# A change to a kernel

A Trainium2 kernel in raw Bass. Each change is traced through the code before it is run; then its result is given, and at the end why.

## The inputs

From the reference program:

~~~python
D_MODEL = 1024
BATCH = 1
SEQ = 1024
DEPTH = 2
N_MIXERS = 2
N_CONV_LAYERS = (DEPTH + N_MIXERS - 1) // N_MIXERS
N_MLA_LAYERS = DEPTH // N_MIXERS
CONV_WIDTH = 3
N_HEADS = 8
Q_LORA_RANK = 384
KV_LORA_RANK = 256
QK_NOPE_DIM = 128
QK_ROPE_DIM = 64
QK_HEAD_DIM = QK_NOPE_DIM + QK_ROPE_DIM
V_HEAD_DIM = 128
LATENT_DIM = Q_LORA_RANK + KV_LORA_RANK + QK_ROPE_DIM
ROPE_THETA = 10000.0
Q_BLOCK = 128
N_GROUPS = 8
EXPERTS_PER_GROUP = 8
N_EXPERTS = N_GROUPS * EXPERTS_PER_GROUP
TOP_K = 2
D_FF_EXPERT = 384
MOE_BLOCK = 128
RMS_EPS = 1e-6
MAX_POS_OFFSET = 1024
kernel_name = 'hybrid_conv_mla_hier_moe_encoder'
_drawn_inputs = setup_inputs
def setup_inputs(seed: int = 0) -> dict:
    key = jax.random.key(seed)
    ks = iter(jax.random.split(key, 32))
    f32 = jnp.float32
    def w(shape, fan_in):
        return jax.random.normal(next(ks), shape, f32) * (fan_in ** -0.5)
    def gain(shape):
        return 1.0 + 0.02 * jax.random.normal(next(ks), shape, f32)
    x = jax.random.normal(next(ks), (BATCH, SEQ, D_MODEL), f32)
    offsets = jax.random.randint(next(ks), (BATCH, 1), 0, MAX_POS_OFFSET, dtype=jnp.int32)
    positions = offsets + jnp.arange(SEQ, dtype=jnp.int32)[None, :]
    nc, nm, L = N_CONV_LAYERS, N_MLA_LAYERS, DEPTH
    return {
        'x': x,
        'positions': positions,
        'conv_norm_w': gain((nc, D_MODEL)),
        'conv_w_in': w((nc, D_MODEL, 3 * D_MODEL), D_MODEL),
        'conv_k': w((nc, CONV_WIDTH, D_MODEL), CONV_WIDTH),
        'conv_w_out': w((nc, D_MODEL, D_MODEL), D_MODEL),
        'mla_norm_w': gain((nm, D_MODEL)),
        'mla_w_down': w((nm, D_MODEL, LATENT_DIM), D_MODEL),
        'mla_q_lat_norm': gain((nm, Q_LORA_RANK)),
        'mla_kv_lat_norm': gain((nm, KV_LORA_RANK)),
        'mla_w_q_up': w((nm, Q_LORA_RANK, N_HEADS * QK_HEAD_DIM), Q_LORA_RANK),
        'mla_w_kv_up': w((nm, KV_LORA_RANK, N_HEADS * (QK_NOPE_DIM + V_HEAD_DIM)), KV_LORA_RANK),
        'mla_q_head_norm': gain((nm, QK_HEAD_DIM)),
        'mla_k_head_norm': gain((nm, QK_HEAD_DIM)),
        'mla_w_out': w((nm, N_HEADS * V_HEAD_DIM, D_MODEL), N_HEADS * V_HEAD_DIM),
        'ffn_norm_w': gain((L, D_MODEL)),
        'router_w_group': w((L, D_MODEL, N_GROUPS), D_MODEL),
        'router_b_group': 0.01 * jax.random.normal(next(ks), (L, N_GROUPS), f32),
        'router_w_expert': w((L, D_MODEL, N_EXPERTS), D_MODEL),
        'router_b_expert': 0.01 * jax.random.normal(next(ks), (L, N_EXPERTS), f32),
        'exp_w_gate': w((L, N_EXPERTS, D_MODEL, D_FF_EXPERT), D_MODEL),
        'exp_w_up': w((L, N_EXPERTS, D_MODEL, D_FF_EXPERT), D_MODEL),
        'exp_w_down': w((L, N_EXPERTS, D_FF_EXPERT, D_MODEL), D_FF_EXPERT),
    }
def setup_inputs(seed=0):
    import zlib
    import numpy as np
    out = dict(_drawn_inputs(seed))
    spreads = {}
    factors = {'mla_norm_w': 8.0,
     'mla_q_lat_norm': 8.0,
     'mla_kv_lat_norm': 8.0,
     'mla_q_head_norm': 8.0,
     'mla_k_head_norm': 8.0,
     'router_b_group': 5.728,
     'router_b_expert': 4.174}
    for name, (base, spread) in spreads.items():
        noise = np.random.default_rng([zlib.crc32(name.encode()), seed]).standard_normal(out[name].shape)
        drawn = base * np.exp(spread * noise) if base else spread * noise
        out[name] = __import__('jax').numpy.asarray(drawn.astype(out[name].dtype))
    for name, factor in factors.items():
        out[name] = (out[name] * factor).astype(out[name].dtype)
    return out
~~~

## The kernel

This version passes the check below. Parts that the changes do not touch are left out, as marked.

~~~python
from contextlib import ExitStack
import numpy as np
import concourse.bass as bass
from concourse import mybir
F32 = mybir.dt.float32
I32 = mybir.dt.int32
BF16 = mybir.dt.bfloat16
F32R = mybir.dt.float32r
ALU = mybir.AluOpType
ACT = mybir.ActivationFunctionType
X = mybir.AxisListType.X
P = 128
D, S = 1024, 1024
KD = D // P
NT = S // P
# ... lines 16 to 20 left out
KF = FF // P
RANKS = 64
MAXR = 2 * S // RANKS
NH, NOPE, ROPE, VD = 8, 128, 64, 128
QD = NOPE + ROPE
QL, KVL = 384, 256
LAT = QL + KVL + ROPE
# ... lines 28 to 34 stand in the diff
    if isinstance(value, int) and value <= 0:
        return
    eng.wait_ge(sem, value)
class Chain:
    def __init__(self, eng, sem):
        self.eng, self.sem, self.base, self.n = eng, sem, 0, 0
    def at(self, base):
        self.base, self.n = base, 0
    def mark(self, ins):
        ins.then_inc(self.sem, 1)
        self.n += 1
    def sync(self, ins=None):
        if ins is not None:
            self.mark(ins)
        self.eng.wait_ge(self.sem, self.base + self.n)
class Core:
    def __init__(self, nc, ins, out, ctx):
# ... lines 52 to 57 left out
        self.hT = sb("hT", [P, KD, S])
        self.rows_at = -(-nc.sbuf_base // 32) * 32
        assert self.rows_at == self.hT_at + 4 * KD * S
        self.rows = sb("rows", [P, 4, D])
# ... lines 62 to 65 left out
        self.ident = sb("ident", [P, P])
        self.before = sb("before", [P, P], BF16)
# ... lines 68 to 89 left out
        self.arena = sb("arena", [P, self.arena_words])
        self.route_words = 2996
        at = self.arena_words - self.route_words
# ... lines 93 to 104 left out
        self.whole_arena = self.arena[:, :]
# ... lines 106 to 109 left out
        self.ps = ctx.enter_context(nc.psum_tensor("ps", [P, 8, BANK], F32))
        self.h_rows = nc.dram_tensor("h_rows", [S, D], F32, kind="Internal").ap()
        self.y_rows = nc.dram_tensor("y_rows", [2 * S, D], F32, kind="Internal").ap()
    def typed(self, name, at, shape, dt, place=None):
        place = self.arena_at if place is None else place
        t = self.nc.alloc_sbuf_tensor_at(name, shape, dt, offset=place + 4 * at)
        return t[tuple(slice(None) for _ in shape)]
    def carve(self, place=None):
        at = [0]
# ... lines 119 to 132 left out
        piece.at = at
        return piece
def bc(ap, axis, n):
    a = ap.unsqueeze(axis)
    shape = list(a.shape)
    shape[axis] = n
    return a.broadcast_to(shape)
# ... lines 140 to 149 left out
class Norm:
    def __init__(self, c, sems, which, route, banks, logit_bank=None, split=None):
# ... lines 152 to 156 left out
        self.squares = sems("norm_squares")
        self.var_ready = sems("norm_var_ready")
        self.rstd_ready = sems("norm_rstd_ready")
        self.rows_ready = sems("norm_rows_ready")
# ... lines 161 to 168 left out
    def act_squares(self, act, t):
# ... lines 170 to 175 left out
        act.activation(c.rows[:, t % 4, :], c.x[:, t, :], ACT.Square,
                       accum_out=c.sumsq[:, t:t + 1]).then_inc(self.squares, 1)
    def dve_var(self, dve, t):
        c = self.c
        dve.wait_ge(self.squares, t + 1)
# ... lines 181 to 187 left out
    def act_rows(self, act, t):
        c = self.c
        act.wait_ge(self.rstd_ready, t + 1)
        row, xt = c.rows[:, t % 4, :], c.x[:, t, :]
        if self.route:
            row = row.rearrange("p (h m j) -> p m h j", h=2, j=4)
            xt = xt.rearrange("p (m h j) -> p m h j", h=2, j=4)
        act.activation(row, xt, ACT.Copy, scale=c.rstd[:, t:t + 1]).then_inc(self.rows_ready, 1)
    def sp_store(self, sp, t):
        c = self.c
        sp.wait_ge(self.rows_ready, t + 1)
        sp.dma_start(c.h_rows[t * P:(t + 1) * P, :], c.rows[:, t % 4, :]).then_inc(self.rows_stored[t % 4], 16)
# ... lines 200 to 239 left out
    def dve_evacuate_split(self, dve, t):
# ... lines 241 to 247 left out
        for g in range(2):
            dve.wait_ge(self.high_ready, 2 * t + g + 1)
            for j in range(4):
                k = 4 * g + j
                ins = dve.scalar_tensor_tensor(out=self.split[:, 1, k, cols], in0=c.ps[:, self.banks[g], j * P:(j + 1) * P],
# ... lines 253 to 255 left out
    def pe_route(self, pe, t):
        c = self.c
        wait(pe, self.logits_copied, t)
        at = (t % 2) * P
# ... lines 260 to 265 left out
    def act_logits(self, act, t):
# ... lines 267 to 269 left out
        at = (t % 2) * P
        act.activation(c.logits[:, t, :], c.ps[:, self.logit_bank, at:at + NL],
                       ACT.Copy, scale=c.rstd[:, t:t + 1]).then_inc(self.logits_copied, 1)
    def dve_route(self, dve, t):
# ... lines 274 to 276 left out
        ts = slice(t, t + 2)
# ... lines 278 to 320 left out
        for k in range(2):
            at = 2 * (k * NT + t)
# ... lines 323 to 360 left out
class OutProjection:
# ... lines 362 to 460 left out
    def pe_program(self, pe, y_ready):
        c = self.c
        def product(t, h):
            n = 2 * t + h
            wait(pe, self.x_added, n - 3)
            bank = c.ps[:, n % 4, :]
# ... lines 467 to 499 left out
def conv_phase(c, experts, places):
# ... lines 501 to 541 left out
    x_low_ready = sems("x_low_ready")
# ... lines 543 to 552 left out
    with nc.Block() as block:
# ... lines 554 to 644 left out
        def _(act):
# ... lines 646 to 662 left out
            def squares(t):
                wait(act, x_squares, t - 3)
                act.activation(c.rows[:, t % 4, :], c.x[:, t, :], ACT.Square, accum_out=c.sumsq[:, t:t + 1]).then_inc(x_squares, 1)
# ... lines 666 to 698 left out
        def _(dve):
            def low_x(t):
                for g in range(2):
                    dve.wait_ge(x_high_ready, 2 * t + g + 1)
                    for j in range(4):
                        k, cols = 4 * g + j, slice(t * P, (t + 1) * P)
                        last = dve.scalar_tensor_tensor(out=hT_split[:, LOW, k, cols],
                                                        in0=c.ps[:, TURN_BANKS[t][g], j * P:(j + 1) * P],
                                                        scalar=c.norm_w[:, 0, k:k + 1], in1=hT_split[:, HIGH, k, cols],
                                                        op0=ALU.mult, op1=ALU.subtract)
                    last.then_inc(x_low_ready, 1)
            def find_var(t):
                dve.wait_ge(x_squares, t + 1)
                dve.tensor_scalar(c.var[:, t:t + 1], c.sumsq[:, t:t + 1], 1.0 / D, EPS,
                                  ALU.mult, ALU.add).then_inc(x_var_ready, 1)
# ... lines 714 to 760 left out
        def _(pe):
            pe.wait_ge(consts, N_CONST)
            def turn_x(t):
                pe.wait_ge(x_loaded[t], 16)
                for g in range(2):
                    if t >= 4:
                        pe.wait_ge(x_low_ready, 2 * (t - 1 if t > 4 else 0) + g + 1)
                    for j in range(4):
                        k = 4 * g + j
                        last = pe.transpose(c.ps[:, TURN_BANKS[t][g], j * P:(j + 1) * P],
                                            c.x[:, t, k * P:(k + 1) * P], c.ident[:, :])
                    last.then_inc(x_turned, 1)
# ... lines 773 to 781 left out
            def multiply(ct):
                for h in range(HT):
                    n = HT * ct + h
                    wait(pe, z_half, n - 1)
                    wait(pe, gb_scaled, n - 1)
                    if isinstance(n, int) and n < HT:
                        pe.wait_ge(x_low_ready, 2 * NT // HT * (n + 1))
# ... lines 789 to 814 left out
class LatentPlaces:
    LOW_AT, HIGH_AT, RING_AT, EARLY_AT = 7296, 7296 + KD * LAT, 7296 + 2 * KD * LAT, 23680
    def __init__(self, c, sems):
        self.c = c
        self.w_lat = c.arena[:, 0:KD * LAT].rearrange("p (k m) -> p k m", m=LAT)
        self.w_high = c.typed("w_lat_high", self.HIGH_AT, [P, KD, LAT], F32R)
        self.w_low = c.typed("w_lat_low", self.LOW_AT, [P, KD, LAT], F32R)
# ... lines 822 to 829 stand in the diff
        self.qk_gain = c.attn_gain[:, KQ + KKV:]
        self.rope_gain = c.rope_gain
        self.piece_t = piece
# ... lines 833 to 836 left out
        self.y_loaded = [sems(f"y_pair_loaded{i}") for i in range(Y_RING)]
# ... lines 838 to 840 left out
    def load_small(self, sp):
        c, ins, loaded = self.c, self.c.ins, self.small_loaded
        sp.dma_start(c.pos_i[:, :], ins["positions"][0].rearrange("(t p) -> p t", p=P)).then_inc(loaded, 16)
        sp.dma_start(self.lat_gain[:, 0:KQ], ins["mla_q_lat_norm"][0].rearrange("(k p) -> p k", p=P)).then_inc(loaded, 16)
        sp.dma_start(self.lat_gain[:, KQ:KQ + KKV],
                     ins["mla_kv_lat_norm"][0].rearrange("(k p) -> p k", p=P)).then_inc(loaded, 16)
        for i, name in enumerate(("mla_q_head_norm", "mla_k_head_norm")):
            sp.dma_start(self.qk_gain[:, 2 * i:2 * i + 1], ins[name][0, 0:NOPE].rearrange("(p a) -> p a", a=1)).then_inc(loaded, 16)
            sp.dma_start(self.rope_gain[:, i, :], ins[name][0, NOPE:QD].partition_broadcast(P)).then_inc(loaded, 16)
    SMALL = 7
    def load_y(self, sp, t):
        src = self.c.y_rows.rearrange("(k t p) d -> t p k d", k=2, p=P)[t]
        sp.dma_start(self.y_pair[t % Y_RING], src).then_inc(self.y_loaded[t % Y_RING], 16)
# ... lines 854 to 857 left out
    def dve_low(self, dve):
        for k in range(KD):
            dve.wait_ge(self.high_ready, k + 1)
            dve.scalar_tensor_tensor(out=self.w_low[:, k, :], in0=self.w_lat[:, k, :],
                                     scalar=self.c.norm_w[:, 2, k:k + 1], in1=self.w_high[:, k, :],
                                     op0=ALU.mult, op1=ALU.subtract).then_inc(self.low_ready, 1)
def moe_phase(c, layer, experts, places=None):
# ... lines 865 to 867 left out
    last = places is None
# ... lines 869 to 938 left out
    with nc.Block() as block:
# ... lines 940 to 1178 left out
        def _(pe):
# ... lines 1180 to 1206 left out
            def turn_x(g, slot):
                pe.wait_ge(gather_done[slot], g * 8 + (16 - 8 * slot))
                pe.wait_ge(xT_ready, g + free(0))
                rows = gathered[:, slot, :].rearrange("p (m j) -> p j m", j=4)
                for j in range(4):
                    last_ = pe.transpose(c.ps[:, slot, j * P:(j + 1) * P], rows[:, j, :], c.ident[:, :])
                last_.then_inc(x_turned, 1)
# ... lines 1214 to 1224 left out
            def turn_h(g, slot):
                pe.wait_ge(gate_up_copied, g + done(0))
                pe.wait_ge(hidden_ready, g + free(0))
                rows = gate_up[:, slot, :].rearrange("p (m j) -> p j m", j=KF)
# ... lines 1229 to 1267 left out
def attention_phase(c, experts, places):
# ... lines 1269 to 1271 left out
    latT = piece(KQ + KKV, S)
    w_q = piece(2, KQ, QD)
    w_kv = piece(2, KKV, NOPE + VD)
    heads_at = (KQ + KKV) * S + 2 * (KQ * QD + KKV * (NOPE + VD))
    K_SETS = 3
    k_split = c.typed("k_split", heads_at, [P, 2, K_SETS, S], F32R)
# ... lines 1278 to 1289 stand in the diff
    q_k_rows = piece_r(2, 4, P)
    raw = piece_r(2, QD + NOPE + VD)
    junk = (piece_t(QD + NOPE), c.logits[:, :, :].rearrange("p t n -> p (t n)")[:, 0:QD + NOPE])
    rot = piece(4, ROPE)
    head_sumsq = piece_t(2, 2)
    head_sum2 = piece_t(2, 2)
    head_var = piece_t(2, 2)
    head_rstd = piece_t(2, 2)
    k_rope_sumsq = piece_t(NT, 2)
# ... lines 1299 to 1303 left out
    lat_var = piece_t(NT, 3)
    lat_rstd = piece_t(NT, 3)
    eps_var = piece_t(NT, 1)
# ... lines 1307 to 1322 stand in the diff
    w_out_low = c.typed("mla_w_out_low", 2 * KD * D, [P, 2, KD, BANK], F32R)
    y_split = c.typed("mla_y_split", 0, [P, 2, 2, KD, P], F32R)
    probs = c.rows
    oT = c.hT
    HR = ROPE // 2
    SCALE = float(QD) ** -0.5
# ... lines 1329 to 1333 left out
    sin_out = sems("sin_out")
# ... lines 1335 to 1338 left out
    x_low_ready = sems("x_low_ready")
    x_squares = sems("x_squares")
    x_var_ready = sems("x_var_ready")
    lat_products = sems("lat_products")
# ... lines 1343 to 1346 left out
    lat_scaled = sems("lat_scaled")
    lat_turned = sems("lat_turned")
    latT_ready = sems("latT_ready")
    k_rope_ready = sems("k_rope_ready")
    up_products = sems("up_products")
    raw_copied = sems("raw_copied")
    head_squares = sems("head_squares")
# ... lines 1354 to 1357 left out
    rows_ready = sems("rows_ready")
    v_copied = sems("v_copied")
# ... lines 1360 to 1363 left out
    qk_turned = sems("qk_turned")
    qkT_ready = sems("qkT_ready")
# ... lines 1366 to 1381 left out
    freqs = (10000.0 ** (-np.arange(0, ROPE, 2) / ROPE)).astype(np.float32)
    TWO_PI = 2 * np.pi
    PI_A = float(np.float32(6.28125))
    PI_B = float(np.float32(np.round((TWO_PI - PI_A) * 2**22) / 2**22))
    PI_C = float(np.float32(TWO_PI - PI_A - PI_B))
    ROUND = 1.5 * 2.0**23
# ... lines 1388 to 1394 stand in the diff
    with nc.Block() as block:
        @block.sync
        def _(sp):
            def load_head(h, slot):
                w = ins["mla_w_q_up"][0].rearrange("(k p) (h m) -> p k h m", p=P, h=NH)
                sp.dma_start(w_q[:, slot, :, :], w[:, :, bass.ds(h, 1), :].rearrange("p k a m -> p (k a) m")
# ... lines 1401 to 1407 left out
            for t in range(Y_RING, NT):
                sp.wait_ge(x_squares, t - Y_RING + 1)
                places.load_y(sp, t)
            with sp.Fori(1, NH // 2) as pair:
                for slot in range(2):
                    sp.wait_ge(up_products, NT * (2 * pair + slot - 1))
                    load_head(2 * pair + slot, slot)
            sp.wait_ge(up_products, TILES)
            sp.wait_ge(scores, 2 * (TILES - NT))
# ... lines 1417 to 1419 left out
        def _(pool):
            for i in range(HR):
                pool.memset(inv_freq[:, i:i + 1], float(freqs[i])).then_inc(freq_set, 1)
# ... lines 1423 to 1429 stand in the diff
                h, i, slot = p // NT, p % NT, p % 2
                pool.wait_ge(head_var_ready, p + 1)
                pool.tensor_tensor(head_rstd[:, slot, :], head_var[:, slot, :], c.minus_half[:, 0:2],
# ... lines 1433 to 1455 stand in the diff
        def _(act):
            def split_x(t):
                for g in range(2):
                    act.wait_ge(x_turned, 2 * t + g + 1)
                    act.activation(hT_split[:, t % 2, HIGH, 4 * g:4 * g + 4, :],
                                   c.ps[:, X_BANKS[g], :].rearrange("p (a m) -> p a m", m=P), ACT.Copy
                                   ).then_inc(x_high_ready, 1)
            def square_x(t):
                act.wait_ge(x_added, t + 1)
                act.activation(places.y_pair[t % Y_RING][:, 0, :], c.x[:, t, :], ACT.Square,
                               accum_out=c.sumsq[:, t:t + 1]).then_inc(x_squares, 1)
# ... lines 1467 to 1487 stand in the diff
                if t + 1 < NT:
                    split_x(t + 1)
                    square_x(t + 1)
                if t == TRIG_AT:
# ... lines 1492 to 1507 stand in the diff
                wait(act, probs_turned[1], s - 1)
                act.activation(probs[:, slot, :], c.ps[:, 2 * slot:2 * slot + 2, :].rearrange("p a b -> p (a b)"),
                               ACT.Exp, bias=minus_max[:, slot, :], scale=SCALE,
                               accum_out=row_sum[:, slot, :]).then_inc(exps, 1)
# ... lines 1512 to 1515 left out
            def high_probs(s):
                for g, used in enumerate((half_products, pair_products)):
                    act.wait_ge(probs_turned[g], s + 1)
                    wait(act, used, s // 2)
                    act.activation(probsT[:, HIGH, 4 * g:4 * g + 4, (s % 2) * P:(s % 2 + 1) * P],
                                   c.ps[:, PROB_BANKS[g], :].rearrange("p (a m) -> p a m", m=P),
                                   ACT.Copy).then_inc(p_high_ready[g], 1)
            def copy_out(q):
# ... lines 1524 to 1530 stand in the diff
                    exp(s)
                    high_probs(s - 1)
# ... lines 1533 to 1546 left out
        def _(dve):
            trig = Chain(dve, trig_step)
            def angles():
                dve.wait_ge(freq_set, HR + 3)
                dve.wait_ge(places.small_loaded, 16 * places.SMALL)
                trig.sync(dve.tensor_copy(pos_f, c.pos_i[:, :]))
                trig.sync(dve.tensor_tensor(angle, bc(pos_f, 2, HR), bc(inv_freq, 1, NT), ALU.mult))
                trig.sync(dve.tensor_scalar(turns_, angle, 1.0 / TWO_PI, ROUND, ALU.mult, ALU.add))
                trig.sync(dve.tensor_scalar(turns_, turns_, -ROUND, None, ALU.add))
            def reduce_angles():
                for part in (PI_A, PI_B, PI_C):
                    trig.sync(dve.scalar_tensor_tensor(out=angle, in0=turns_, scalar=-part, in1=angle,
                                                       op0=ALU.mult, op1=ALU.add))
            def sine_inputs():
                trig.sync(dve.tensor_scalar(turns_, angle, PI_MAX / 2, -TWO_PI, ALU.is_gt, ALU.mult))
                trig.sync(dve.scalar_tensor_tensor(out=turns_, in0=angle, scalar=TWO_PI / 4, in1=turns_,
                                                   op0=ALU.add, op1=ALU.add))
                dve.tensor_scalar(angle, angle, PI_MAX, -PI_MAX, ALU.min, ALU.max).then_inc(sin_in, 1)
                dve.tensor_scalar(turns_, turns_, PI_MAX, -PI_MAX, ALU.min, ALU.max).then_inc(sin_in, 1)
            def combine(t):
                dve.wait_ge(places.y_loaded[t % Y_RING], 16 * (t // Y_RING + 1))
                for k in range(2):
                    wait(dve, pair_added, t + 1 if k == 1 else 0)
                    dve.scalar_tensor_tensor(out=c.x[:, t, :], in0=places.y_pair[t % Y_RING][:, k, :],
                                             scalar=c.gates[:, k, t:t + 1], in1=c.x[:, t, :], op0=ALU.mult,
                                             op1=ALU.add).then_inc((pair_added, x_added)[k], 1)
            def low_x(t):
                for g in range(2):
                    dve.wait_ge(x_high_ready, 2 * t + g + 1)
                    ks = slice(4 * g, 4 * g + 4)
                    dve.tensor_tensor(hT_split[:, t % 2, LOW, ks, :],
                                      c.ps[:, X_BANKS[g], :].rearrange("p (a m) -> p a m", m=P),
                                      hT_split[:, t % 2, HIGH, ks, :], ALU.subtract).then_inc(x_low_ready, 1)
            def x_var(t):
                dve.wait_ge(x_squares, t + 1)
                dve.tensor_scalar(lat_var[:, t, 2:3], c.sumsq[:, t:t + 1], 1.0 / D, EPS,
                                  ALU.mult, ALU.add).then_inc(x_var_ready, 1)
                dve.tensor_scalar(eps_var[:, t, :], c.sumsq[:, t:t + 1], EPS / D, EPS * EPS,
                                  ALU.mult, ALU.add).then_inc(x_var_ready, 1)
            def find_lat_var(t):
                dve.wait_ge(lat_squares, 2 * t + 2)
                dve.wait_ge(x_var_ready, 2 * t + 2)
                for i, width in enumerate((QL, KVL)):
                    last = dve.scalar_tensor_tensor(out=lat_var[:, t, i:i + 1], in0=lat_sumsq[:, t, i:i + 1],
                                                    scalar=1.0 / width, in1=eps_var[:, t, :], op0=ALU.mult, op1=ALU.add)
# ... lines 1592 to 1622 stand in the diff
                    a, b = half * HR, (half + 1) * HR
                    o = (1 - half) * HR
# ... lines 1625 to 1639 stand in the diff
                wait(dve, head_rstd_ready, p - 1)
                dve.tensor_tensor(head_sum2[:, slot, :], head_sumsq[:, slot, :], k_rope_sumsq[:, p % NT, :],
                                  ALU.add).then_inc(head_step, 1)
                dve.wait_ge(head_step, p + 1)
                dve.tensor_scalar(head_var[:, slot, :], head_sum2[:, slot, :], 1.0 / QD, EPS,
                                  ALU.mult, ALU.add).then_inc(head_var_ready, 1)
# ... lines 1646 to 1660 stand in the diff
                dve.wait_ge(qk_turned, p + 1)
                q_high, k_high = q_split[:, HIGH, :, cols], k_split[:, par, 0:2, cols]
                dve.tensor_copy(q_high, turned[:, 0:2, :]).then_inc(qk_high_ready, 1)
                dve.tensor_tensor(k_high, turned[:, 2:4, :], bc(qk_gain[:, 2:4], 2, P), ALU.mult).then_inc(qk_high_ready, 1)
# ... lines 1665 to 1670 left out
                dve.tensor_tensor(below, turned[ROPE:P, 3, :], below, ALU.subtract).then_inc(qkT_ready, 1)
            def find_max(s):
                slot = s % 2
                for half in range(2):
                    dve.wait_ge(scores, 2 * s + half + 1)
                    dve.tensor_reduce(row_max[:, slot, half:half + 1], c.ps[:, 2 * slot + half, :],
                                      X, ALU.max).then_inc(max_found, 1)
# ... lines 1678 to 1680 left out
            def low_probs(s, g):
                dve.wait_ge(p_high_ready[g], s + 1)
                out = slice((s % 2) * P, (s % 2 + 1) * P)
                dve.tensor_tensor(probsT[:, LOW, 4 * g:4 * g + 4, out],
                                  c.ps[:, PROB_BANKS[g], :].rearrange("p (a m) -> p a m", m=P),
                                  probsT[:, HIGH, 4 * g:4 * g + 4, out], ALU.subtract).then_inc(p_low_ready[g], 1)
            def invert(s):
                dve.wait_ge(exps, s + 1)
# ... lines 1689 to 1701 stand in the diff
                    if s + AHEAD_TURN < TILES:
                        rotate(s + AHEAD_TURN)
                    invert(s)
# ... lines 1705 to 1716 left out
                if s + AHEAD_UP < TILES:
                    find_var(s + AHEAD_UP)
            for g in range(2):
                low_probs(TILES - 1, g)
            dve.wait_ge(router_loaded, 16 * 4)
# ... lines 1722 to 1735 stand in the diff
                for g in range(2):
                    for j in range(4):
                        k = 4 * g + j
                        last = pe.transpose(c.ps[:, X_BANKS[g], j * P:(j + 1) * P],
                                            c.x[:, t, k * P:(k + 1) * P], c.ident[:, :])
                    last.then_inc(x_turned, 1)
            def latents(t, part):
                m0, m1 = ((0, QL), (QL, LAT))[part]
                bank = 2 * (t % 2) + part
                for k in range(KD):
                    if part == 0 and k % 4 == 0:
                        pe.wait_ge(x_low_ready, 2 * t + k // 4 + 1)
                    for a, b in PARTS:
                        w = (w_lat_high, w_lat_low)[b]
# ... lines 1750 to 1783 stand in the diff
                q = slice(s % NT * P, (s % NT + 1) * P)
                for half in range(2):
                    if s % NT == 0:
                        pe.wait_ge(qkT_ready, s + 4 * (half + 1))
                    keys = slice(half * BANK, (half + 1) * BANK)
# ... lines 1789 to 1795 left out
            def turn_probs(s, turned):
                pe.wait_ge(probs_ready, s + 1)
                pe.wait_ge(qkT_ready, turned)
                for g in range(2):
                    wait(pe, p_low_ready[g], s)
                    for j in range(4):
                        kt = 4 * g + j
# ... lines 1803 to 1805 left out
            def weigh(q, part):
                if part == 0:
                    pe.wait_ge(v_copied, NT * (q // 4 + 1))
                    wait(pe, pair_copied, q)
# ... lines 1810 to 1827 stand in the diff
                    weigh(s // 2 - 1, 1)
                if s > 0:
                    turn_probs(s - 1, min(s + AHEAD_TURN - 1 + 1, TILES))
                if s + AHEAD_UP < TILES:
                    up(s + AHEAD_UP)
                if s % 2 == 0 and s > 0:
                    weigh(s // 2 - 1, 0)
                if s + AHEAD_TURN < TILES:
                    wait(pe, p_low_ready[0], s)
# ... lines 1837 to 1843 left out
    sems.all += places.sems.all
    sems.clear()
def build_trunk(nc, ins, out):
    with ExitStack() as ctx:
# ... lines 1848 to 1850 left out
        places = LatentPlaces(c, Sems(nc, "latent"))
# ... lines 1852 to 1872 left out
~~~

## The check

Each version is built for the chip and then run in the instruction-level simulator with its race detector on. The run must end, and the outputs must be finite and agree with the reference within bounds. A version can fail by a data race, a semaphore race, a deadlock, NaN or inf, wrong values, a read of memory that it has not written, or a refusal by the build. The simulator fills memory that was never written with NaN and refuses most reads of bytes that still belong to an earlier tile.

## Change 1, to the kernel above

~~~diff
--- before.py
+++ after.py
@@ -28,7 +28,7 @@
 KQ, KKV = QL // P, KVL // P
 HIGH, LOW = 0, 1
 PARTS = ((HIGH, HIGH), (HIGH, LOW), (LOW, HIGH))
-Y_RING = 6
+Y_RING = 3
 AHEAD, DOWN_AHEAD = 8, 8
 GU_SLOTS, DOWN_SLOTS = 4, 4
 def wait(eng, sem, value):
@@ -822,8 +822,8 @@
         def ring(words):
             return [words[:, i * 2 * D:(i + 1) * 2 * D].rearrange("p (k d) -> p k d", d=D) for i in range(2)]
         hT = c.hT[:, :, :].rearrange("p k s -> p (k s)")
-        self.y_pair = (ring(c.arena[:, self.RING_AT:self.RING_AT + 4 * D]) + ring(hT[:, 4 * D:8 * D])
-                       + ring(c.rows[:, :, :].rearrange("p a d -> p (a d)")))
+        self.y_pair = ring(hT[:, 4 * D:8 * D]) + [c.arena[:, self.RING_AT:self.RING_AT + 2 * D]
+                                                  .rearrange("p (k d) -> p k d", d=D)]
         self.hT_split = c.typed("hT_tile_split", 0, [P, 2, 2, KD, P], F32R, c.hT_at)
         piece = c.carve(c.turned[:, :, :, :].rearrange("p a k m -> p (a k m)"))
         self.lat_gain = c.attn_gain[:, 0:KQ + KKV]
@@ -1278,12 +1278,19 @@
     q_split = c.typed("q_split", heads_at + 2 * K_SETS * S, [P, 2, 2, S], F32R)
     v_at = heads_at + (2 * K_SETS + 4) * S
     V_RING = 3 * NT
-    v_split = c.typed("v_split", v_at, [P, 2, V_RING, VD], F32R)
+    v_split = c.typed("v_split", v_at, [P, V_RING, 2, VD], F32R)
+    V_FIRST = 12
+    raw_early = c.whole_arena[:, v_at + 20 * 2 * VD:v_at + 20 * 2 * VD + 2 * (QD + NOPE + VD)].rearrange(
+        "p (i m) -> p i m", i=2)
+    assert places.RING_AT + 2 * D == v_at + V_FIRST * 2 * VD
+    assert v_at + 20 * 2 * VD + 2 * (QD + NOPE + VD) <= places.EARLY_AT
     probsT = c.typed("probsT", v_at + 2 * V_RING * VD, [P, 2, NT, 2 * P], F32R)
     piece = c.carve(c.whole_arena[:, v_at + 2 * V_RING * VD + 4 * NT * P:])
     piece_t, rope_gain = places.piece_t, places.rope_gain
     lat_gain, qk_gain = places.lat_gain, places.qk_gain
-    piece_r = c.carve(c.rows[:, 2:4, :].rearrange("p a d -> p (a d)"))
+    rows_words = c.rows[:, :, :].rearrange("p a d -> p (a d)")
+    rows_early = rows_words.rearrange("p (i j m) -> p i j m", i=NT, j=4)
+    piece_r = c.carve(rows_words[:, 2 * D:])
     k_rope = piece_t(NT, ROPE)
     cos_q = piece_t(NT, ROPE)
     sin_q = piece_t(NT, ROPE)
@@ -1307,16 +1314,14 @@
     early_piece = c.carve(c.whole_arena[:, places.EARLY_AT:])
     lat_rows = early_piece(2, QL + KVL)
     k_raw = early_piece(NT, ROPE)
-    k_tables = c.carve(c.whole_arena[:, places.EARLY_AT + early_piece.at[0]:])
-    lat_junk = early_piece(2, QL + KVL)
     pos_f = early_piece(NT)
     inv_freq = early_piece(ROPE // 2)
     angle = early_piece(NT, ROPE // 2)
     turns_ = early_piece(NT, ROPE // 2)
     sine = early_piece(NT, ROPE // 2)
     cosine = early_piece(NT, ROPE // 2)
-    k_tmp = k_tables(NT, ROPE)
-    k_tmp2 = k_tables(NT, ROPE)
+    k_tmp = early_piece(NT, ROPE)
+    k_tmp2 = early_piece(NT, ROPE)
     hT_split, w_lat_high, w_lat_low = places.hT_split, places.w_high, places.w_low
     w_out = c.arena[:, 0:KD * D].rearrange("p (h k d) -> p h k d", h=2, k=KD)
     w_out_high = c.typed("mla_w_out_high", KD * D, [P, 2, KD, BANK], F32R)
@@ -1388,7 +1393,17 @@
     PI_MAX = float(np.nextafter(np.float32(np.pi), np.float32(0)))
     LAST = NH - 1
     X_BANKS = (4, 7)
-    TRIG_AT = 5
+    TRIG_AT = 2
+    LAT_BANK, EARLY_BANK = 5, 6
+    EARLY_QK_BANKS = (7, 4)
+    def q_k_place(p):
+        return rows_early[:, p, :, :] if p < NT else q_k_rows[:, p % 2, :, :]
+    def raw_place(p):
+        return (raw_early if p < NT else raw)[:, p % 2, :]
+    def up_bank(p):
+        return EARLY_BANK if p < AHEAD_UP else 4
+    def v_place(p):
+        return (p + V_FIRST) % V_RING
     PROB_BANKS = (5, 6)
     TILES = NH * NT
     AHEAD_UP, AHEAD_TURN = NT + 1, NT
@@ -1423,7 +1438,7 @@
             pool.memset(k_rope_sumsq[:, :, 0:1], 0.0).then_inc(freq_set, 1)
             for i in (1, 3):
                 pool.memset(qk_gain[:, i:i + 1], 1.0).then_inc(freq_set, 1)
-            for t in range(NT):
+            def find_lat_rstd(t):
                 pool.wait_ge(lat_var_ready, t + 1)
                 pool.tensor_tensor(lat_rstd[:, t, :], lat_var[:, t, :], c.minus_half[:, :], ALU.pow).then_inc(lat_rstd_ready, 1)
             def head_tile(p):
@@ -1433,23 +1448,29 @@
                                    ALU.pow).then_inc(head_rstd_ready, 1)
                 pool.wait_ge(raw_copied, p + 1)
                 pool.wait_ge(head_rstd_ready, p + 1)
-                wait(pool, qk_turned, p - 1)
-                q_row, k_row, k_rot = (q_k_rows[:, slot, j, :] for j in (0, 2, 3))
+                if p >= NT:
+                    pool.wait_ge(qk_turned, p - 1)
+                q_row, k_row, k_rot = (q_k_place(p)[:, j, :] for j in (0, 2, 3))
+                row = raw_place(p)
                 wait(pool, rot_step, 3 * (p - 1))
-                pool.tensor_scalar(rot[:, 2 + slot, :], raw[:, slot, NOPE:QD], head_rstd[:, slot, 0:1], None,
+                pool.tensor_scalar(rot[:, 2 + slot, :], row[:, NOPE:QD], head_rstd[:, slot, 0:1], None,
                                    ALU.mult).then_inc(rope_scaled, 1)
-                pool.tensor_scalar(q_row, raw[:, slot, 0:NOPE], head_rstd[:, slot, 0:1], None, ALU.mult)
-                pool.tensor_scalar(k_row, raw[:, slot, QD:QD + NOPE], head_rstd[:, slot, 1:2], None, ALU.mult)
+                pool.tensor_scalar(q_row, row[:, 0:NOPE], head_rstd[:, slot, 0:1], None, ALU.mult)
+                pool.tensor_scalar(k_row, row[:, QD:QD + NOPE], head_rstd[:, slot, 1:2], None, ALU.mult)
                 pool.tensor_scalar(k_rot.rearrange("p (a m) -> p a m", a=2), bc(k_rope[:, i, :], 1, 2),
                                    head_rstd[:, slot, 1:2], None, ALU.mult).then_inc(rows_scaled, 1)
                 if i == 0:
                     wait(pool, pair_products, 4 * (h - 2))
-                value = raw[:, slot, QD + NOPE:]
-                high = v_split[:, HIGH, p % V_RING, :]
+                value = row[:, QD + NOPE:]
+                high = v_split[:, v_place(p), HIGH, :]
                 pool.tensor_copy(high, value).then_inc(v_high_ready, 1)
                 pool.wait_ge(v_high_ready, p + 1)
-                pool.tensor_tensor(v_split[:, LOW, p % V_RING, :], value, high, ALU.subtract).then_inc(v_copied, 1)
-            for p in range(TILES):
+                pool.tensor_tensor(v_split[:, v_place(p), LOW, :], value, high, ALU.subtract).then_inc(v_copied, 1)
+            for t in range(NT):
+                find_lat_rstd(t)
+                if t >= 2:
+                    head_tile(t - 2)
+            for p in range(NT - 2, TILES):
                 head_tile(p)
             out_projection.pool_program(pool)
         @block.scalar
@@ -1467,21 +1488,36 @@
             def finish_lat(t):
                 a, b = 2 * (t % 2), 2 * (t % 2) + 1
                 act.wait_ge(lat_products, 2 * t + 2)
-                act.activation(lat_junk[:, t % 2, 0:QL], c.ps[:, a, 0:QL], ACT.Square,
+                wait(act, lat_turned, 2 * (t - 1))
+                act.activation(lat_rows[:, t % 2, 0:QL], c.ps[:, a, 0:QL], ACT.Square,
                                accum_out=lat_sumsq[:, t, 0:1]).then_inc(lat_squares, 1)
-                act.activation(lat_junk[:, t % 2, QL:], c.ps[:, b, 0:KVL], ACT.Square,
+                act.activation(lat_rows[:, t % 2, QL:], c.ps[:, b, 0:KVL], ACT.Square,
                                accum_out=lat_sumsq[:, t, 1:2]).then_inc(lat_squares, 1)
                 act.wait_ge(lat_rstd_ready, t + 1)
-                wait(act, lat_turned, 2 * (t - 1))
                 act.activation(lat_rows[:, t % 2, 0:QL], c.ps[:, a, 0:QL], ACT.Copy,
                                scale=lat_rstd[:, t, 0:1]).then_inc(lat_scaled, 1)
                 act.activation(lat_rows[:, t % 2, QL:], c.ps[:, b, 0:KVL], ACT.Copy,
                                scale=lat_rstd[:, t, 1:2]).then_inc(lat_scaled, 1)
                 act.activation(k_raw[:, t, :], c.ps[:, b, KVL:KVL + ROPE], ACT.Copy,
                                scale=lat_rstd[:, t, 2:3]).then_inc(lat_scaled, 1)
+            def squares(p):
+                slot = p % 2
+                act.wait_ge(up_products, p + 1)
+                wait(act, rows_ready, p - 1)
+                wait(act, v_copied, p - 1)
+                if p == NT:
+                    act.wait_ge(qk_turned, NT)
+                bank = c.ps[:, up_bank(p), :]
+                act.activation(junk[slot][:, 0:QD], bank[:, 0:QD], ACT.Square,
+                               accum_out=head_sumsq[:, slot, 0:1]).then_inc(head_squares, 1)
+                act.activation(junk[slot][:, QD:], bank[:, QD:QD + NOPE], ACT.Square,
+                               accum_out=head_sumsq[:, slot, 1:2]).then_inc(head_squares, 1)
+                act.activation(raw_place(p), bank[:, 0:QD + NOPE + VD], ACT.Copy).then_inc(raw_copied, 1)
             for t in range(NT + 1):
                 if t >= 1:
                     finish_lat(t - 1)
+                if t >= 3:
+                    squares(t - 3)
                 if t == 0:
                     split_x(0)
                     square_x(0)
@@ -1492,16 +1528,6 @@
                     for i, (src, dst) in enumerate(((angle, sine), (turns_, cosine))):
                         act.wait_ge(sin_in, i + 1)
                         act.activation(dst, src, ACT.Sin).then_inc(sin_out, 1)
-            def squares(p):
-                slot = p % 2
-                act.wait_ge(up_products, p + 1)
-                wait(act, rows_ready, p - 1)
-                wait(act, v_copied, p - 1)
-                act.activation(junk[slot][:, 0:QD], c.ps[:, 4, 0:QD], ACT.Square,
-                               accum_out=head_sumsq[:, slot, 0:1]).then_inc(head_squares, 1)
-                act.activation(junk[slot][:, QD:], c.ps[:, 4, QD:QD + NOPE], ACT.Square,
-                               accum_out=head_sumsq[:, slot, 1:2]).then_inc(head_squares, 1)
-                act.activation(raw[:, slot, :], c.ps[:, 4, 0:QD + NOPE + VD], ACT.Copy).then_inc(raw_copied, 1)
             def exp(s):
                 slot = s % 2
                 act.wait_ge(bias_ready, s + 1)
@@ -1524,7 +1550,7 @@
                 act.wait_ge(pair_products, q + 1)
                 act.activation(oT[:, q // 4, (q % 4) * 2 * P:(q % 4 + 1) * 2 * P], c.ps[:, 7, 0:2 * P],
                                ACT.Copy).then_inc(pair_copied, 1)
-            for p in range(AHEAD_UP):
+            for p in range(NT - 2, AHEAD_UP):
                 squares(p)
             for s in range(TILES):
                 if s % 2 == 1:
@@ -1592,31 +1618,12 @@
                     if i == 0:
                         last.then_inc(lat_step, 1)
                 last.then_inc(lat_var_ready, 1)
-            def finish_lat(t):
-                for g, (k0, n) in enumerate(((0, KQ), (KQ, KKV))):
-                    dve.wait_ge(lat_turned, 2 * t + g + 1)
-                    dve.tensor_tensor(latT[:, k0:k0 + n, t * P:(t + 1) * P],
-                                      c.ps[:, 5 + g, 0:n * P].rearrange("p (a m) -> p a m", m=P),
-                                      bc(lat_gain[:, k0:k0 + n], 2, P), ALU.mult).then_inc(latT_ready, 1)
-            trig_parts = {2: angles, 3: reduce_angles, 4: sine_inputs}
-            combine(0)
-            low_x(0)
-            combine(1)
-            x_var(0)
-            for t in range(NT + 2):
-                if 1 <= t < NT + 1:
-                    find_lat_var(t - 1)
-                if t >= 2:
-                    finish_lat(t - 2)
-                if t + 2 < NT:
-                    combine(t + 2)
-                if t + 1 < NT:
-                    low_x(t + 1)
-                    x_var(t + 1)
-                if t in trig_parts:
-                    trig_parts[t]()
-            dve.wait_ge(sin_out, 2)
-            dve.wait_ge(lat_scaled, 3 * NT)
+            def finish_lat(t, g):
+                k0, n = ((0, KQ), (KQ, KKV))[g]
+                dve.wait_ge(lat_turned, 2 * t + g + 1)
+                dve.tensor_tensor(latT[:, k0:k0 + n, t * P:(t + 1) * P],
+                                  c.ps[:, LAT_BANK, 0:n * P].rearrange("p (a m) -> p a m", m=P),
+                                  bc(lat_gain[:, k0:k0 + n], 2, P), ALU.mult).then_inc(latT_ready, 1)
             def tables(cos_w, sin_w, gain):
                 g = rope_gain[:, gain, :]
                 for half in range(2):
@@ -1625,15 +1632,15 @@
                     trig.mark(dve.tensor_tensor(cos_w[:, :, a:b], cosine, bc(g[:, a:b], 1, NT), ALU.mult))
                     trig.mark(dve.scalar_tensor_tensor(out=sin_w[:, :, a:b], in0=sine, scalar=(-1.0, 1.0)[half],
                                                        in1=bc(g[:, o:o + HR], 1, NT), op0=ALU.mult, op1=ALU.mult))
-            tables(cos_q, sin_q, 0)
-            tables(k_tmp, k_tmp2, 1)
-            trig.sync()
-            trig.mark(dve.tensor_tensor(k_tmp, k_tmp, k_raw, ALU.mult))
-            trig.mark(dve.tensor_tensor(k_tmp2[:, :, 0:HR], k_tmp2[:, :, 0:HR], k_raw[:, :, HR:], ALU.mult))
-            trig.sync(dve.tensor_tensor(k_tmp2[:, :, HR:], k_tmp2[:, :, HR:], k_raw[:, :, 0:HR], ALU.mult))
-            trig.sync(dve.tensor_tensor(k_rope, k_tmp, k_tmp2, ALU.add))
-            trig.sync(dve.tensor_tensor(k_tmp, k_raw, k_raw, ALU.mult))
-            trig.sync(dve.tensor_reduce(k_rope_sumsq[:, :, 1], k_tmp, X, ALU.add))
+            def rope_of_keys(t0, t1):
+                ts = slice(t0, t1)
+                dve.wait_ge(lat_scaled, 3 * t1)
+                trig.mark(dve.tensor_tensor(k_tmp[:, ts, :], k_tmp[:, ts, :], k_raw[:, ts, :], ALU.mult))
+                trig.mark(dve.tensor_tensor(k_tmp2[:, ts, 0:HR], k_tmp2[:, ts, 0:HR], k_raw[:, ts, HR:], ALU.mult))
+                trig.sync(dve.tensor_tensor(k_tmp2[:, ts, HR:], k_tmp2[:, ts, HR:], k_raw[:, ts, 0:HR], ALU.mult))
+                trig.sync(dve.tensor_tensor(k_rope[:, ts, :], k_tmp[:, ts, :], k_tmp2[:, ts, :], ALU.add))
+                trig.sync(dve.tensor_tensor(k_tmp[:, ts, :], k_raw[:, ts, :], k_raw[:, ts, :], ALU.mult))
+                trig.sync(dve.tensor_reduce(k_rope_sumsq[:, ts, 1], k_tmp[:, ts, :], X, ALU.add))
             def find_var(p):
                 slot = p % 2
                 dve.wait_ge(head_squares, 2 * p + 2)
@@ -1646,15 +1653,49 @@
             def rotate(p):
                 slot, i = p % 2, p % NT
                 dve.wait_ge(rope_scaled, p + 1)
-                wait(dve, qk_turned, p - 1)
+                if p >= NT:
+                    dve.wait_ge(qk_turned, p - 1)
                 rope_in = rot[:, 2 + slot, :]
                 dve.tensor_tensor(rot[:, 0, 0:HR], rope_in[:, HR:], sin_q[:, i, 0:HR], ALU.mult).then_inc(rot_step, 1)
                 dve.tensor_tensor(rot[:, 0, HR:], rope_in[:, 0:HR], sin_q[:, i, HR:], ALU.mult).then_inc(rot_step, 1)
                 dve.tensor_tensor(rot[:, 1, :], rope_in, cos_q[:, i, :], ALU.mult).then_inc(rot_step, 1)
                 dve.wait_ge(rot_step, 3 * p + 3)
-                dve.tensor_tensor(q_k_rows[:, slot, 1, :].rearrange("p (a m) -> p a m", a=2), bc(rot[:, 0, :], 1, 2),
+                dve.tensor_tensor(q_k_place(p)[:, 1, :].rearrange("p (a m) -> p a m", a=2), bc(rot[:, 0, :], 1, 2),
                                   bc(rot[:, 1, :], 1, 2), ALU.add).then_inc(rows_ready, 1)
                 dve.wait_ge(rows_ready, p + 1)
+            combine(0)
+            low_x(0)
+            combine(1)
+            x_var(0)
+            for t in range(NT + 1):
+                if t >= 2:
+                    finish_lat(t - 2, 0)
+                if t >= 1:
+                    find_lat_var(t - 1)
+                if t + 2 < NT:
+                    combine(t + 2)
+                if t >= 2:
+                    finish_lat(t - 2, 1)
+                if t + 1 < NT:
+                    low_x(t + 1)
+                    x_var(t + 1)
+                if t == 0:
+                    angles()
+                if t == 1:
+                    reduce_angles()
+                    sine_inputs()
+                if t == 3:
+                    dve.wait_ge(sin_out, 2)
+                    tables(cos_q, sin_q, 0)
+                    tables(k_tmp, k_tmp2, 1)
+                    trig.sync()
+                    rope_of_keys(0, 2)
+                if t >= 4:
+                    rope_of_keys(t - 2, t - 1)
+                if t >= 3:
+                    find_var(t - 3)
+                if t >= 4:
+                    rotate(t - 4)
             def split_qk(p, bank):
                 par, cols = p // NT % 2, slice(p % NT * P, (p % NT + 1) * P)
                 turned = c.ps[:, bank, :].rearrange("p (j m) -> p j m", m=P)
@@ -1689,13 +1730,24 @@
                 dve.reciprocal(row_rec[:, s % 2, :], row_sum[:, s % 2, :]).then_inc(rec_ready, 1)
             dve.tensor_tensor(qk_gain[:, 2:3], qk_gain[:, 2:3], qk_gain[:, 0:1], ALU.mult).then_inc(gain_joined, 1)
             dve.wait_ge(gain_joined, 1)
-            for p in range(AHEAD_UP):
-                find_var(p)
-                if p >= 1:
-                    rotate(p - 1)
-                if p >= 2:
-                    split_qk(p - 2, 5 + p % 2)
-            split_qk(NT - 1, 5 + (NT - 1) % 2)
+            dve.wait_ge(lat_products, 2 * NT)
+            def split_early(p):
+                split_qk(p, EARLY_QK_BANKS[p % 2])
+            split_early(0)
+            finish_lat(NT - 1, 0)
+            split_early(1)
+            finish_lat(NT - 1, 1)
+            rope_of_keys(NT - 1, NT)
+            find_var(NT - 2)
+            rotate(NT - 3)
+            split_early(2)
+            find_var(NT - 1)
+            rotate(NT - 2)
+            split_early(3)
+            find_var(NT)
+            rotate(NT - 1)
+            for p in range(4, NT):
+                split_early(p)
             for s in range(TILES):
                 find_max(s)
                 if s % 2 == 1:
@@ -1722,14 +1774,14 @@
             out_projection.dve_program(dve)
         @block.tensor
         def _(pe):
-            def turn_latents(t):
+            def turn_latents(t, g):
+                k0, n = ((0, KQ), (KQ, KKV))[g]
                 pe.wait_ge(lat_scaled, 3 * t + 3)
-                for g, (k0, n) in enumerate(((0, KQ), (KQ, KKV))):
-                    wait(pe, latT_ready, 2 * t + g - 1)
-                    for j in range(n):
-                        last = pe.transpose(c.ps[:, 5 + g, j * P:(j + 1) * P],
-                                            lat_rows[:, t % 2, (k0 + j) * P:(k0 + j + 1) * P], c.ident[:, :])
-                    last.then_inc(lat_turned, 1)
+                wait(pe, latT_ready, 2 * t + g)
+                for j in range(n):
+                    last = pe.transpose(c.ps[:, LAT_BANK, j * P:(j + 1) * P],
+                                        lat_rows[:, t % 2, (k0 + j) * P:(k0 + j + 1) * P], c.ident[:, :])
+                last.then_inc(lat_turned, 1)
             def turn_x(t):
                 pe.wait_ge(x_added, t + 1)
                 wait(pe, x_low_ready, 2 * t)
@@ -1750,34 +1802,41 @@
                         last = pe.matmul(c.ps[:, bank, 0:m1 - m0], hT_split[:, t % 2, a, k, :], w[:, k, m0:m1],
                                          start=(k == 0 and a == b), stop=(k == KD - 1 and a == LOW))
                 last.then_inc(lat_products, 1)
-            turn_x(0)
-            for t in range(NT):
-                wait(pe, lat_scaled, 3 * (t - 1))
-                latents(t, 0)
-                if t + 1 < NT:
-                    turn_x(t + 1)
-                latents(t, 1)
-                if t >= 1:
-                    turn_latents(t - 1)
             def up(p):
                 h, i, slot = p // NT, p % NT, p // NT % 2
                 wait(pe, raw_copied, p)
                 if i == 0:
                     pe.wait_ge(head_w_loaded[slot], 32 * (h // 2 + 1))
+                if p < NT:
+                    pe.wait_ge(latT_ready, 2 * p + 2)
+                bank = c.ps[:, up_bank(p), :]
                 lat_cols = slice(i * P, (i + 1) * P)
                 for k in range(KQ):
-                    pe.matmul(c.ps[:, 4, 0:QD], latT[:, k, lat_cols], w_q[:, slot, k, :],
+                    pe.matmul(bank[:, 0:QD], latT[:, k, lat_cols], w_q[:, slot, k, :],
                               start=(k == 0), stop=(k == KQ - 1))
                 for k in range(KKV):
-                    last = pe.matmul(c.ps[:, 4, QD:QD + NOPE + VD], latT[:, KQ + k, lat_cols], w_kv[:, slot, k, :],
+                    last = pe.matmul(bank[:, QD:QD + NOPE + VD], latT[:, KQ + k, lat_cols], w_kv[:, slot, k, :],
                                      start=(k == 0), stop=(k == KKV - 1))
                 last.then_inc(up_products, 1)
             def turn_qk(p, bank):
                 pe.wait_ge(rows_ready, p + 1)
                 pe.wait_ge(rows_scaled, p + 1)
                 for j in range(4):
-                    last = pe.transpose(c.ps[:, bank, j * P:(j + 1) * P], q_k_rows[:, p % 2, j, :], c.ident[:, :])
+                    last = pe.transpose(c.ps[:, bank, j * P:(j + 1) * P], q_k_place(p)[:, j, :], c.ident[:, :])
                 last.then_inc(qk_turned, 1)
+            turn_x(0)
+            for t in range(NT):
+                wait(pe, lat_scaled, 3 * (t - 1))
+                latents(t, 0)
+                if t >= 2:
+                    turn_latents(t - 2, 1)
+                if t + 1 < NT:
+                    turn_x(t + 1)
+                latents(t, 1)
+                if t >= 1:
+                    turn_latents(t - 1, 0)
+                if t >= 2:
+                    up(t - 2)
             def score(s):
                 h, slot = s // NT, s % 2
                 wait(pe, exps, s - 1)
@@ -1810,18 +1869,28 @@
                 pe.wait_ge(p_low_ready[part], 2 * q + 2)
                 for kt in range(4 * part, 4 * part + 4):
                     for a, b in PARTS:
-                        last = pe.matmul(c.ps[:, 7, 0:2 * P], v_split[:, a, (q // 4 * NT + kt) % V_RING, :], probsT[:, b, kt, :],
+                        last = pe.matmul(c.ps[:, 7, 0:2 * P], v_split[:, v_place(q // 4 * NT + kt), a, :], probsT[:, b, kt, :],
                                          start=(kt == 0 and a == b), stop=(kt == NT - 1 and a == LOW))
                 last.then_inc((half_products, pair_products)[part], 1)
-            for p in range(AHEAD_UP):
-                if p < NT:
-                    pe.wait_ge(latT_ready, 2 * p + 2)
-                up(p)
+            def turn_early(p):
                 if p == 0:
-                    turn_latents(NT - 1)
-                if p >= 1:
-                    wait(pe, qkT_ready, p - 2)
-                    turn_qk(p - 1, 5 + (p - 1) % 2)
+                    pe.wait_ge(x_low_ready, 2 * NT)
+                wait(pe, qkT_ready, p - 1)
+                turn_qk(p, EARLY_QK_BANKS[p % 2])
+            turn_latents(NT - 2, 1)
+            turn_early(0)
+            turn_early(1)
+            turn_latents(NT - 1, 0)
+            up(NT - 2)
+            turn_early(2)
+            turn_latents(NT - 1, 1)
+            turn_early(3)
+            up(NT - 1)
+            turn_early(4)
+            turn_early(5)
+            up(NT)
+            turn_early(6)
+            turn_early(7)
             for s in range(TILES):
                 score(s)
                 if s % 2 == 1 and s > 1:
~~~

### Trace

1. Hunks in order.
- `Y_RING` 6 to 3, which sizes `y_loaded`.
- `y_pair` becomes two slots in hT and one at `RING_AT`.
- `v_split` is relaid as [P, V_RING, 2, VD] with `V_FIRST = 12`; `raw_early` and `rows_early` are new.
- `lat_junk` and `k_tables` go; `k_tmp` and `k_tmp2` move to `early_piece`.
- `TRIG_AT` 5 to 2; `LAT_BANK` 5, `EARLY_BANK` 6, `EARLY_QK_BANKS` (7, 4); place helpers.
- Pool: `find_lat_rstd(t)` is interleaved with `head_tile(t - 2)`.
- ACT: squares go into `lat_rows`; `squares(t - 3)` enters the latent loop; `if p == NT: act.wait_ge(qk_turned, NT)` is new.
- DVE: `finish_lat` per group, `rope_of_keys` per tile, and a hand-written tail after the loop.
- PE: `turn_latents(t, g)`, `up(t - 2)` in the loop, `turn_early` in a hand-written tail.

2. Arena addresses, in words. `heads_at` = 5·1024 + 2·(576 + 512) = 7296. `v_at` = 7296 + 10·1024 = 17536. `RING_AT` = 7296 + 2·8·704 = 18560. First assertion: 18560 + 2048 = 20608 and 17536 + 12·256 = 20608, equal. Second: 17536 + 5120 + 896 = 23552, at most 23680. Both hold.

3. Does the early v land on live weights or the y slot? Tiles 0 to 7 use places 12 to 19, words 20608 to 22656. `w_high` ends at 18560 and the y slot at 20608. Disjoint.

4. `raw_early` occupies 22656 to 23552, which is v places 20 to 23. Tile 8 writes place 20, on top of raw slot 0, last read for tile 6. Its `pool.wait_ge(raw_copied, 9)` follows ACT's `wait(act, v_copied, p - 1)` = 7 for tile 8, and seven counts include tile 6. Tile 9 at place 21 touches slot 1 too, and the same wait there requires 8. Ordered.

5. Early pieces: 1280 + 512 + 8 + 32 + 4·256 + 2·512 = 3880 words from 23680, inside the 4096 words of `probsT`. No overlap with the pieces from 27776.

6. `rows_early` covers all 4096 words of `c.rows`. Tiles 4 to 7 lie in words 2048 to 4096, which also hold `q_k_rows` (2048 to 3072) and `raw` (3072 to 3968). Tile 8 writes `q_k_rows` slot 0 over `rows_early[4]`; `pool.wait_ge(qk_turned, p - 1)` needs 7, so tile 4 is turned. ACT's `raw` slot 0 at tile 8 lies over `rows_early[6]`, and slot 1 over tiles 6 and 7. That is what the new `qk_turned >= 8` wait in `squares(8)` protects. The hazard is closed, but the wait's place needs a trace against the other queues.

7. Latent loop, trip t = 3. ACT `finish_lat(2)` waits `lat_turned >= 2`, and PE's turns of latent 0 give both counts by its trip 2. Pool `find_lat_rstd(2)` precedes `head_tile(0)`, which needs DVE `find_var(0)` at t = 3. That needs `squares(0)`, at ACT t = 3 after `finish_lat(2)`; `lat_rstd_ready` 3 is available by then. `rope_of_keys(0, 2)` waits `lat_scaled >= 6`, given by `finish_lat(1)`. The `sin_out` pair comes from ACT at t = 2, fed by DVE at t = 1. No cycle. Trip t = 8 runs `finish_lat(7)` and `squares(5)` on ACT, `find_var(5)` and `rotate(4)` on DVE, in the same pattern.

8. Is `lat_rows` overwritten while PE still reads it? For latent 7 the moved wait asks `lat_turned >= 12`, so latent 5 in the same slot has been fully turned. Square then Copy on one slot have `lat_rstd_ready` between them, which depends on the squares' completion. Safe.

9. Banks. `LAT_BANK` is reused after `latT_ready >= 2t + g`, so the previous group is read. Bank 6 takes `up(p)` after `raw_copied >= p`. Banks 7 and 4 pass from x turns to `turn_early(0)` after `x_low_ready >= 16`. The y ring: `load_y(3)` waits `x_squares >= 1`, so slot 0 is free.

10. The tails. PE: `turn_latents(6, 1)`, `turn_early(0)`, `turn_early(1)`, `turn_latents(7, 0)`, `up(6)`, ..., `up(7)`, `turn_early(4)`, `turn_early(5)`, `up(8)`, `turn_early(6)`, `turn_early(7)`. ACT: `for p in range(NT - 2, AHEAD_UP)`, i.e. `squares(6)`, `squares(7)`, `squares(8)`. DVE ends with `find_var(NT)`, `rotate(NT - 1)`, then `split_early(4)` to `split_early(7)`.

11. DVE before that point: `split_early(3)` waits `qk_turned >= 4`, and PE's `turn_early(3)` needs `rows_ready >= 4` and `qkT_ready >= 2`, all available. PE then reaches `up(7)`; `raw_copied >= 7` comes from `squares(6)`. `turn_early(4)` needs `qkT_ready >= 3` and `turn_early(5)` needs 4, given by `split_early(2)` and `split_early(3)`. `up(8)` needs `raw_copied >= 8` from `squares(7)`, whose waits are satisfiable. `turn_early(6)` asks `qkT_ready >= 5`.

12. Can `turn_early(6)` run while DVE sits in `find_var(8)`? The fifth `qkT_ready` comes from `split_early(4)`, which stands after `find_var(8)` and `rotate(7)` on DVE. And `find_var(8)` waits `head_squares >= 2·8 + 2 = 18`. Counts 17 and 18 come only from `squares(8)`.

13. `squares(8)` has p == NT, so ACT waits `qk_turned >= 8` before its first Square. Each `turn_qk` adds one, so count 8 is `turn_early(7)`. That requires `rows_ready >= 8`, which is `rotate(7)`, also after `find_var(8)`. So the loop is: DVE `find_var(8)` needs ACT `squares(8)`, which needs PE `turn_early(7)`, which needs DVE `rotate(7)` and `split_early(4)`, queued behind `find_var(8)`.

14. Could another line break the cycle? `head_squares` is incremented only in `squares` among printed lines, and `qk_turned` only in `turn_qk`; main-loop `turn_qk` calls come after the early ones on PE. The removed prologue had no wait of `squares` on `qk_turned`. No schedule avoids the loop, since each engine here issues its waits in its own program order.

15. Weighing: memory and bank handovers traced above close, and the circular wait is certain on every schedule. It involves ACT, PE and DVE at tile 8 of the early tail. The forecast is that the kernel hangs there, with DVE on `head_squares` 18, ACT on `qk_turned` 8 and PE on `qkT_ready` 5.

Verdict before the run: it deadlocks (chance of passing: 3 in 100).

### Result

The version deadlocked.

~~~text
DeadlockException: Deadlock detected!
simulate(): machine quiescent with 14 timeline(s) still parked — deadlock:
  Core 0: DVE waits for ACT, ACT waits for PE, PE waits for DVE.
  The program has branches, so an instruction said to be still to come may never run.
  Core 0: DVE is stuck at I-6550 (EventSemaphore, just before kernel.py:1648): mla_head_squares (Sem148) is 16 and must be >= 18. ACT I-4987 (Activation, kernel.py:1511) would add 1, but ACT is stuck at it; 111 more instructions would add to it.
  Core 0: ACT is stuck at I-4987 (Activation, kernel.py:1511): mla_qk_turned (Sem106) is 6 and must be >= 8. PE I-9541 (Matmult, kernel.py:1825) would add 1, but comes 4 instructions after I-9537, where PE is stuck; 57 more instructions would add to it.
  Core 0: PE is stuck at I-9537 (EventSem
~~~

## Trying a fix

Steps 12 and 13 already name this loop. `mla_head_squares` at 16 of 18 is `find_var(8)` on DVE, `mla_qk_turned` at 6 of 8 is `squares(8)` on ACT; PE's line is cut, but six turns done puts it at `turn_early(6)`. The repair moves `find_var(NT)` behind the last split.

~~~diff
--- before.py
+++ after.py
@@ -1745,8 +1745,8 @@
             rotate(NT - 2)
             split_early(3)
-            find_var(NT)
             rotate(NT - 1)
             for p in range(4, NT):
                 split_early(p)
+            find_var(NT)
             for s in range(TILES):
                 find_max(s)
~~~

`rotate(7)` needs only tile 7's statistics. With it, `split_early(4)` and `split_early(5)` ahead of `find_var(8)`, PE reaches `qk_turned` 8, ACT runs `squares(8)`, and DVE gets its 18. Semaphore totals are unchanged, and `find_var(8)` still precedes `rotate(8)` in the main loop. Banks 4 and 7 are freed by `qkT_ready` 8 in `score(0)`. The remaining risk is a race or wrong value in left-out main-loop lines, which the early stop hid. Chance of passing: 82 in 100.

The patched version passed the check.

The run confirms that the circle is gone and that no check fails behind it; the patched version was not run on a chip. It cures the fault. "`rotate(7)` needs only tile 7's statistics" is too narrow: its `rope_scaled` 8 also needs `raw_copied` 8 and `rot_step` 18. The patch puts `find_var(8)`, and with it Pool's `head_tile(8)`, behind `split_early(6)` and `split_early(7)`. `squares(8)` is not held by them: it needs `qk_turned` 8, for which `split_early(5)` is the last split required. So by the code `find_var(NT)` could stand right after `split_early(5)`, untested.

## Why change 1 failed

The rule comes from the code: a wait blocks everything behind it on its own engine, so three waits can form a circle. In the first kernel `squares` had no wait on `qk_turned`, so `find_var(NT)` could stand ahead of the last rotate and splits.

The Trainium skill's page on debugging hangs lists an unsatisfiable set of semaphore waits as a cause, so a chip would hang too (not run).

The trace in hindsight. The forecast was right. Steps 12 and 13 decided it, and they hold. Recounted and matching: 3880 words, 22656 to 23552, `lat_turned` 12, `qkT_ready` 5. Step 14 leans on left-out lines for the main-loop `turn_qk` calls, though each of these comes later on PE. The patched version keeps the addresses and bank handovers of steps 2 to 9, so its pass settles those doubts for the simulator, not for the chip.

To carry over. When a change, such as an overlay of a buffer, adds a wait to a software-pipelined stage, list what the other engines must still do to satisfy it, and check that none of that work is queued behind an instruction that waits, directly or through another engine, for the same stage; where it is, move the wait or that instruction.
